# A change to a kernel

A Trainium2 kernel in raw Bass. Each change is traced through the code before it is run; then its result is given, and at the end why.

## The inputs

From the reference program:

~~~python
D_MODEL = 1024
BATCH = 1
SEQ = 512
DEPTH = 1
GRID_W = 64
CTX_LEN = 256
NORM_EPS = 1e-6
N_MOD = 6
NA_HEADS = 16
NA_HEAD_DIM = 64
NA_WIDTH = NA_HEADS * NA_HEAD_DIM
NA_KH = 8
NA_KW = 16
ROPE_BASE = 10000.0
SSD_WIDTH = 2 * D_MODEL
SSD_HEAD_DIM = 64
SSD_HEADS = SSD_WIDTH // SSD_HEAD_DIM
SSD_GROUPS = 4
SSD_STATE = 128
SSD_CONV = 5
SSD_CHUNK = 128
SSD_XBC = SSD_WIDTH + 2 * SSD_GROUPS * SSD_STATE
N_EXPERTS = 16
EXPERT_FF = 2048
EC_CAPACITY_FACTOR = 2
IN_COLS = 3 * NA_WIDTH + SSD_WIDTH + SSD_XBC + 2 * SSD_HEADS + 2 * D_MODEL
DEPTH_2 = 2
HEAD_DIM = 64
N_HEADS = D_MODEL // HEAD_DIM
N_HEADS_A = N_HEADS // 4
N_HEADS_B = N_HEADS // 4
N_HEADS_C = N_HEADS - N_HEADS_A - N_HEADS_B
WIDTH_A = N_HEADS_A * HEAD_DIM
WIDTH_B = N_HEADS_B * HEAD_DIM
WIDTH_C = N_HEADS_C * HEAD_DIM
DIFF_DIM = HEAD_DIM // 2
ROPE_THETA = 500000.0
ROPE_FRACTION = 4
Q_BLOCK = 128
MOBA_BLOCK = 256
MOBA_TOPK = 3
MOBA_Q_CHUNK = 32
SW_BLOCK = 128
CONV_WIDTH = 3
EPS = 1e-6
def setup_inputs(seed=0):
    out = dict(first_inputs(seed))
    for name, value in second_inputs(seed + 1).items():
        if name != "x":
            out[name + "_2"] = value
    return out
def setup_inputs(seed=0):
    import zlib
    import numpy as np
    out = dict(_drawn_inputs(seed))
    spreads = {}
    factors = {'norm_post_ffn': 7.358,
     'na_rpb': 8.0,
     'ssd_d_skip': 3.347,
     'g_mix_2': 3.477,
     'lambda_k1_2': 4.677,
     'lambda_q2_2': 3.232,
     'lambda_k2_2': 3.15,
     'g_diff_2': 5.768,
     'g_ffn_2': 3.087,
     'conv_b_2': 5.911,
     'g_final_2': 2.839}
    for name, (base, spread) in spreads.items():
        noise = np.random.default_rng([zlib.crc32(name.encode()), seed]).standard_normal(out[name].shape)
        drawn = base * np.exp(spread * noise) if base else spread * noise
        out[name] = jnp.asarray(drawn.astype(out[name].dtype))
    for name, factor in factors.items():
        out[name] = (out[name] * factor).astype(out[name].dtype)
    return out
~~~

## The kernel

This version passes the check below. Parts that the changes do not touch are left out, as marked.

~~~python
import itertools
import math
import numpy as np
import concourse.bass as bass
from concourse import mybir
from contextlib import ExitStack
F32 = mybir.dt.float32
I32 = mybir.dt.int32
ALU = mybir.AluOpType
ACT = mybir.ActivationFunctionType
AX = mybir.AxisListType
EPS = 1e-6
NEG = -1e30
MAGIC = 12582912.0
WSLOT = 2048
# ... lines 16 to 18 left out
    parts, at, n = [], {}, 0
# ... lines 20 to 22 left out
        at[name] = (n, n + a.shape[1])
# ... lines 24 to 26 left out
        at[group] = (sum(b - a for g, (a, b) in at.items() if len(g) == 1), n)
# ... lines 28 to 62 left out
class Marks:
    def __init__(self):
        self.at, self.count, self.final = {}, {}, False
    def restart(self):
        self.count, self.final = {}, True
    def up(self, sem, *keys, by=1):
        v = self.count.get(id(sem), 0) + by
        self.count[id(sem)] = v
        for k in keys:
            assert self.at.setdefault(k, (sem, v)) == (sem, v), k
        return sem, by
# ... lines 74 to 87 left out
class Pool:
    def __init__(self, bufs):
        self.bufs, self.place = bufs, {}
# ... lines 91 to 93 left out
    def take(self, key, among=None):
        free = [k for k in among or range(len(self.bufs)) if k not in self.held]
        k = min(free, key=lambda k: self.taken.get(k, k - 100))
        self.n += 1
        before, self.taken[k], self.user[k], self.place[key] = self.user.get(k), self.n, key, k
        return self.bufs[k], before
    def hold(self, *keys):
        self.held.update(self.place[key] for key in keys)
    def let(self, *keys):
        for key in keys:
# ... lines 104 to 106 left out
    def of(self, key):
        return self.bufs[self.place.get(key, 0)]
# ... lines 109 to 129 left out
def take(steps, n):
    for _ in range(n):
        next(steps)
        yield
# ... lines 134 to 139 left out
def build(nc, A, out):
    ctx = ExitStack()
    with ctx:
# ... lines 143 to 145 left out
        def S(name):
            if name not in sems:
                sems[name] = ctx.enter_context(nc.semaphore(name))
            return sems[name]
        M = Marks()
        up, at, now, mark = M.up, M.get, M.now, M.mark
        def sb(a, n):
            return arena[:, a:a + n]
        def r3(ap, n):
            return ap.rearrange("p (a b) -> p a b", b=n)
# ... lines 156 to 162 left out
        def place(n):
# ... lines 164 to 179 left out
        NW = 5
        WR = place(NW * WSLOT)
# ... lines 182 to 194 left out
        PALL, PA, PG = list(range(8)), [3, 4, 5, 6, 7], [0, 1, 2]
# ... lines 196 to 200 left out
        W = ring([WR[:, i * WSLOT:(i + 1) * WSLOT] for i in range(NW)])
        slots = list(range(NW))
        def sp_block(sp, key, nk, n, src):
            buf, before = W.take(key, slots)
            if before:
                sp.wait_ge(*at("wfree", before))
            sp.dma_start(r3(buf[:, 0:nk * n], n), src).then_inc(*up(S(f"w_in{W.place[key]}"), ("wfull", key), by=16))
        def sp_cols(sp, nm, src, rows, c0, n, r0=0):
# ... lines 209 to 216 left out
        def open_bank(pe, key, pool):
            bank, before = PS.take(key, pool)
            if before:
                pe.wait_ge(*at("free", before))
# ... lines 221 to 223 left out
        def pe_gemm(pe, nm, nkt, n, outs, stat, mov, pool, done):
            step = WSLOT // n
            for idx, i in enumerate(outs):
                b = open_bank(pe, (nm, i), pool)
                for kt in range(nkt):
                    if idx == 0 and kt % step == 0:
                        pe.wait_ge(*at("wfull", (nm, kt // step)))
                    w = wt(nm, kt, n)
                    l, r = stat(i, kt, w), mov(i, kt, w)
                    mm = pe.matmul(shaped(b, l, r), l, r, start=kt == 0, stop=kt == nkt - 1)
# ... lines 234 to 236 left out
                    if keys:
                        mm.then_inc(*up(S(done), *keys))
# ... lines 239 to 299 left out
        HALF = [slice(0, 512), slice(512, 1024)]
        def act_half_square(act, src, junk, acc, *keys):
# ... lines 302 to 305 left out
            act.activation(junk, src, ACT.Square, bias=0.0, scale=1.0 / 32, accum_out=acc).then_inc(*up(S("act_half"), *keys))
# ... lines 307 to 358 left out
        HT = r3(sb(BASE, 6144), 768)
# ... lines 360 to 385 left out
        def pe_ada_product(pe, chunk, half):
            a = ("ada", chunk, half)
            b = open_bank(pe, a, PALL)
            for kt in range(8):
                if kt % 4 == 0:
                    pe.wait_ge(*at("wfull", (a, kt // 4)))
                g = kt % 3
                mm = pe.matmul(b[32 * g:32 * g + 32, :], cv3[:, kt, :], wt(a, kt, 512), start=kt < 3, stop=kt > 4)
                if kt % 4 == 3:
                    mm.then_inc(*up(S("pe_ada"), ("wfree", (a, kt // 4)), ("full", a) if kt == 7 else ("half", a)))
# ... lines 396 to 399 left out
        def pe_ada_cols(pe, chunk, half, r):
            b = open_bank(pe, ("cols", chunk, half), PALL)
            pe.wait_ge(*at("ada_r", ("ada", chunk, half)))
            for i in range(4):
                mm = pe.matmul(b[:, 2 * i:2 * i + 2], r[0:96, i * 128:(i + 1) * 128], sel[0:96, :], start=True, stop=True)
            mm.then_inc(*up(S("pe_ada"), ("full", ("cols", chunk, half))))
# ... lines 406 to 448 left out
        def sp_vec(sp, groups, key):
            for col, r, ap, n in vec_src:
                if col in groups:
                    sp.dma_start(stage[r:r + n, col * 128:(col + 1) * 128], ap).then_inc(*up(S(f"vec_in{groups[0]}"), by=16))
            mark(key, S(f"vec_in{groups[0]}"))
        def sp_start(sp):
            sp_vec(sp, (0,), ("vec", 0))
            sp.dma_start(consts, csrc).then_inc(*up(S("consts_in"), ("consts",), by=16))
# ... lines 457 to 464 left out
        def act_square(act, nm, i, src):
# ... lines 466 to 468 left out
            act.activation(junk1, src, ACT.Square, bias=0.0, scale=1.0, accum_out=ssq_of[nm][0][:, i:i + 1]).then_inc(*up(S("act_sq"), ("sq", nm, i)))
        def act_scaled(act, nm, i, src, dst):
            act.activation(dst, src, ACT.Copy, bias=0.0, scale=ssq_of[nm][0][:, i:i + 1]).then_inc(*up(S("act_xn"), ("xn", nm, i)))
        def act_start(act):
            for i in range(4):
                act.dma_start(xin[:, i, :], xT[:, i, :]).then_inc(*up(S(f"x_in{i}"), ("x_in", i), by=16))
            act.dma_start(cin, A["ctx"].rearrange("a (t p) d -> p (a t) d", p=128)).then_inc(*up(S("c_in"), ("c_in",), by=16))
# ... lines 476 to 480 left out
            for i in (0, 1):
                act.wait_ge(*at("x_in", i))
# ... lines 483 to 506 left out
        def dve_scaled(dve, nm, i, src, dst):
            dve.tensor_scalar(dst, src, ssq_of[nm][0][:, i:i + 1], None, ALU.mult).then_inc(*up(S("dve_xn"), ("xn", nm, i)))
# ... lines 509 to 512 left out
        def dve_start(dve):
            dve_vec(dve, 0)
            for i in (2, 3):
                dve.wait_ge(*at("x_in", i))
# ... lines 517 to 570 left out
        def bufs(n, w):
# ... lines 572 to 581 left out
        BF = r3(bufs(1, 3072)[0], 768)
# ... lines 583 to 640 left out
        def act_ada_rest(act):
            act_ssd_rows(act)
            yield from idle(5)
            before = None
            for chunk, half in ADA_REST[4:]:
                c0 = chunk * 1024 + half * 512
                gi, nrm = (0, A["norm_post_mix"]) if chunk == 2 else (1, A["norm_post_ffn"])
                if before:
                    act.wait_ge(*at(*before))
                act.dma_start(ADB[2][0:1, :], A["b_ada"][:, c0:c0 + 512]).then_inc(*up(S("grow_in"), by=16))
                act.dma_start(ADB[3][0:1, :], nrm[:, half * 512:half * 512 + 512]).then_inc(*up(S("grow_in"), ("grow", chunk, half), by=16))
                act.wait_ge(*at("gam_row", chunk, half))
                before = ("gam", chunk, half)
                act.dma_start(gamD[gi:gi + 1, half * 512:half * 512 + 512], ADB[2][0:1, :]).then_inc(*up(S("gam_out"), before, by=16))
                yield
        def pe_conv(pe, nm, i, pool):
            for part, a, z in ((1, 0, 512), (2, 512, 768)):
                b = open_bank(pe, (nm, i, part), pool)
                for kt in range(8):
                    if i == 0 and part == 1 and kt % 4 == 0:
                        pe.wait_ge(*at("wfull", (nm, kt // 4)))
                    if nm == "BF" and i == 0:
                        pe.wait_ge(*at("HT", *(("x", kt) if part == 1 else ("c", kt // 2))))
                    mm = pe.matmul(b[:, 0:z - a], wt(nm, kt, 512)[:, i * 128:(i + 1) * 128], HT[:, kt, a:z], start=kt == 0, stop=kt == 7)
# ... lines 665 to 667 left out
                mm.then_inc(*up(S("pe_conv"), *keys))
# ... lines 669 to 724 left out
        def act_ssd_rows(act):
            wait_all(act, START_END)
            for d, ap in ((dtb[:, 0:32], A["ssd_dt_bias_fwd"]), (dtb[:, 32:64], A["ssd_dt_bias_bwd"]),
                          (nA[:, 0:32], A["ssd_a_log_fwd"]), (nA[:, 32:64], A["ssd_a_log_bwd"]), (dsk, A["ssd_d_skip"])):
                act.dma_start(d, bc1(ap)).then_inc(*up(S("rows_in"), by=16))
            mark(("rows",), S("rows_in"))
            for r in range(8):
                act.dma_start(bass.AP(rp.tensor, 7455 * r, [[59640, 16], [465, 16], [1, 465]]),
                              bass.AP(A["na_rpb"].tensor, 0, [[465, 16], [0, 16], [1, 465]])).then_inc(*up(S("rpb_out"), by=16))
# ... lines 734 to 744 left out
        def pe_dt(pe):
            b = open_bank(pe, "dt", PALL)
            pe.wait_ge(*at("wfull", ("dt", 0)))
            w = r3(W.of(("dt", 0))[:, 0:512], 64)
            for i in range(6):
                for kt in range(8):
                    mm = pe.matmul(b[:, i * 64:(i + 1) * 64], HT[:, kt, i * 128:(i + 1) * 128], w[:, kt, :], start=kt == 0, stop=kt == 7)
            mm.then_inc(*up(S("pe_dt"), ("full", "dt"), ("wfree", ("dt", 0))))
# ... lines 753 to 764 left out
        def act_dt(act):
# ... lines 766 to 783 left out
            act.dma_start(acsD, acT).then_inc(*up(S("acs_out"), ("acD",), by=16))
# ... lines 785 to 862 left out
        def act_proj(act, g):
            def silu(i):
                prev = ("tx", g, i - 2, 4) if i > 1 else ("tx", g - 1, i + 2, 4)
                before = [("full", prev)] if g or i > 1 else []
                if g == 0 and i == 1:
                    before = [("full", ("BF", 3, 2))]
# ... lines 869 to 971 left out
        def pe_second(pe, g, n, pool):
# ... lines 973 to 980 left out
            for h in range(4):
                hh = 4 * hq + h
                mm = pe.matmul(y[:, hh * 64:hh * 64 + 64], r3(rows_of(n_of(g, n), 0), 128)[:, h, :], xs2[g % 2][:, c, hh * 64:hh * 64 + 64], start=True, stop=True)
            mm.then_inc(*up(S("pe_y"), ("yd", g, c, hq)))
            if hq == 0:
                return
            for d, H_ in ((0, hf), (1, hb)):
                b = open_bank(pe, ("yo", g, c, d), pool)
                pe.wait_ge(*at("state", g, d))
                pe.matmul(b, CF[:, g, cs_], H_[:, c, :], start=True, stop=True).then_inc(*up(S("pe_y"), ("full", ("yo", g, c, d))))
# ... lines 991 to 1071 left out
        def act_finish(act, g, part):
            for i in (2 * part, 2 * part + 1):
# ... lines 1074 to 1079 left out
                if t == 11:
                    act.dma_start(dcon, dsrc).then_inc(*up(S("con_in"), ("dcon",), by=16))
                act.dma_start(yD[:, t, :], yTb[t % 2]).then_inc(*up(S(f"y_out{t % 2}"), ("yD", t), by=16))
# ... lines 1083 to 1233 left out
        def pe_att_2(pe, J, pool):
# ... lines 1235 to 1250 left out
            def values(i, u):
# ... lines 1252 to 1264 left out
                for n, (dst, lhs, rhs) in enumerate(steps):
                    for h in range(2):
                        mm = pe.matmul(dst(b[64 * h:64 * h + 64, :]), lhs(h), rhs(h), start=n == 0, stop=n == len(steps) - 1)
                mm.then_inc(*up(S("pe_value"), ("full", ("o2", J.id, p))))
# ... lines 1269 to 1388 left out
        def pe_rope_proj(pe, nm, i, src, key, pool):
            b = open_bank(pe, (key, "raw"), pool)
            if i == 0:
                pe.wait_ge(*at("wfull", (nm, 0)))
            for kt in range(8):
                mm = pe.matmul(b, wt(nm, kt, 256)[:, i * 128:(i + 1) * 128], src[:, kt, 0:512], start=kt == 0, stop=kt == 7)
# ... lines 1395 to 1403 left out
        def dve_rope(dve, key, tmp, sin, half, dests, before=()):
# ... lines 1405 to 1412 left out
            for k in before:
# ... lines 1414 to 1446 left out
        W.bufs += [sb(DSLOT + WSLOT * i, WSLOT) for i in range(4)] + [sb(PB + WSLOT * i, WSLOT) for i in range(4)]
        W.bufs += [sb(SB + 2048, WSLOT), sb(BASE + 4096, WSLOT), sb(SB + 11264, WSLOT), sb(SB + 11264 + WSLOT, WSLOT),
# ... lines 1449 to 1457 left out
        class Near:
# ... lines 1459 to 1481 left out
            def values(self, u):
# ... lines 1483 to 1486 left out
                for g in (3, 2, 1):
                    q0 = 3 - g
                    steps.append((lambda b, q0=q0: b[:, 128 * q0:128 * q0 + 256], left(g),
                                  lambda h, q0=q0: r3(sb(PT1[h] + 128 * q0, 1280), 640)[:, :, 0:128]))
                steps.append((lambda b: b[:, 384:512], left(0), pt(384, 128)))
                steps.append((lambda b: b[:, 0:128], left(0), pt(512, 128)))
# ... lines 1493 to 1500 left out
            def pool_tables(self, pool, i):
                if i % 4 == 3 and i < 31:
                    pool_near_edge(pool, i // 4 + 1)
                elif i % 4 == 0 and i:
                    pool_near_mid(pool, i // 4)
        NEAR = Near()
        def act_near_raw(act, p):
            for c in range(2):
                if p:
                    act.wait_ge(*at("near_tab", p - 1, c, 1))
                src = bass.AP(rp.tensor, (2 * p + c) * 59640 + 224, [[464, 128], [31, 8], [1, 32]])
                act.dma_start(r3(braw[c], 32), src).then_inc(*up(S("near_in"), by=16))
# ... lines 1513 to 1536 left out
        def sp_na_qk(sp, n):
            for nm, c0 in (("q", CQ), ("k", CK)):
                sp_cols(sp, (nm, n), A["w_in"], 1024, c0 + 256 * n, 256)
                yield from idle(2)
        def sp_na_v(sp, m):
            sp_cols(sp, ("v", m), A["w_in"], 1024, CV + 512 * m, 512)
            yield from idle(6)
        def pe_na_qk(pe, n, pool):
            for r in range(4):
                nm, i = ("qk"[r // 2], n), r % 2
                mm = pe_rope_proj(pe, nm, i, HT, ("na", n, r), pool)
                mm.then_inc(*up(S("pe_qk"), ("full", (("na", n, r), "raw")), *([("wfree", (nm, 0))] if r == 1 else [])))
                if r > 1:
                    b = open_bank(pe, ("kc", n, i), pool)
                    for kt in range(8):
                        mm = pe.matmul(b[:, 0:256], wt(nm, kt, 256)[:, i * 128:(i + 1) * 128], HT[:, kt, 512:768], start=kt == 0, stop=kt == 7)
                    mm.then_inc(*up(S("pe_qk"), ("full", ("kc", n, i)), *([("wfree", (nm, 0))] if r == 3 else [])))
# ... lines 1554 to 1610 left out
        def dve_na_qk(dve, n, after=None):
# ... lines 1612 to 1614 left out
            for r in range(4):
                if r:
                    dve_na_rope(dve, n, r - 1)
                elif after is not None:
# ... lines 1619 to 1637 left out
        def sp_gates(sp, nm, c0, half):
            sp_cols(sp, ("g", nm, half), A["w_in"], 1024, c0 + 512 * half, 512)
# ... lines 1640 to 1668 left out
        def act_branch_ssd(act):
            for half in range(2):
                for n, _ in enumerate(act_gates(act, "s", half)):
                    if half == 0 and n == 2:
                        wait_all(act, [*ROWS_END, ("full", ("s2", "na", last_unit(NEAR.units, 2), 1)), ("roped", ("na", 3, 3)), ("full", ("o2", "na", 3))])
                        for a, z, part in yT_parts:
                            act.dma_start(part, yD[:, a:z, :]).then_inc(*up(S("yT_in"), by=16))
# ... lines 1676 to 1735 left out
        def pe_out1(pe):
            for j in range(8):
                pe.wait_ge(*at("uT", j))
            def banks_of(i):
                return [[PS.place[(("wo1", h), i)]] for h in range(2)]
# ... lines 1741 to 1754 left out
        def act_out1(act):
            act.wait_ge(*at("branch_end"))
            act.dma_start(X, xT).then_inc(*up(S("X_io"), ("X_in",), by=16))
            for k in range(4):
                act.wait_ge(*at("gam", 2 if k < 2 else 5, k % 2))
            act.dma_start(gam1, gamD[0:1, :].rearrange("a n -> (a n)").partition_broadcast(128)).then_inc(*up(S("gain_in"), ("gam1",), by=16))
            act.dma_start(iota, fsrc).then_inc(*up(S("iota_in"), ("iota",), by=16))
            act.wait_ge(*at("wr0"))
            act.dma_start(r3(wr_, 32)[:, :, 0:16], A["w_router"].rearrange("(k p) e -> p k e", p=128)).then_inc(*up(S("wr_in"), ("wr",), by=16))
# ... lines 1764 to 1766 left out
            for i in range(4):
# ... lines 1768 to 1774 left out
                act.dma_start(xD[:, i, :], X[:, i, :]).then_inc(*up(S("X_io"), *([("X_out",)] if i == 3 else []), by=16))
            act_tile_cols(act, "r1", 3, 1, HTm, SC2, SH2)
        def dve_out1(dve):
            dve.wait_ge(*at("gam1"))
            dve.wait_ge(*at("X_in"))
            for i in range(4):
                for h in range(2):
                    key = (("wo1", h), i)
                    dve.wait_ge(*at("ms", "r1", h, i))
                    dve.tensor_tensor(mix[:, i % 2, HALF[h]], PS.of(key), gam1[:, HALF[h]], ALU.mult).then_inc(*up(S("dve_res"), ("mg", "r1", i, h)))
                dve_branch_root(dve, "r1", i)
                dve.wait_ge(*now(S("dve_res")))
                for h in range(2):
                    dve.scalar_tensor_tensor(out=X[:, i, HALF[h]], in0=mix[:, i % 2, HALF[h]], scalar=rm[:, i:i + 1], in1=X[:, i, HALF[h]], op0=ALU.mult,
# ... lines 1789 to 1816 left out
        def act_tables(act):
            act.wait_ge(*at("slot"))
            act.wait_ge(*at("xs", "r1", 3, 1))
            act.dma_start(inv2, A["consts"][:, at_["invb"][0]:at_["invb"][0] + 4]).then_inc(*up(S("pos_in"), by=16))
            act.dma_start(posi, A["positions"].rearrange("a n -> (a n)").partition_broadcast(128)).then_inc(*up(S("pos_in"), ("pos",), by=16))
            for i, nme in enumerate(("lambda_q1", "lambda_k1", "lambda_q2", "lambda_k2")):
                act.dma_start(lam4[:, i * 64:(i + 1) * 64], A[nme].rearrange("a n -> (a n)").partition_broadcast(128)).then_inc(
                    *up(S("lam_in"), ("lam_in", i), by=16))
            for h in range(2):
                for l in range(2):
                    act.dma_start(gd[64 * h:64 * h + 64, l:l + 1], A["g_diff"][l:l + 1, :].rearrange("l (f o) -> (l f) o", o=1)).then_inc(
                        *up(S("gd_in"), by=16))
# ... lines 1829 to 1887 left out
        def pe_logits(pe, i, pools):
# ... lines 1889 to 1894 left out
            for kt in range(8):
                g = kt % 4
                mm = pe.matmul(b[32 * g:32 * g + 32, 0:128], r3(wr_, 32)[:, kt, :], HTm[:, kt, i * 128:(i + 1) * 128], start=kt < 4, stop=kt > 3)
            mm.then_inc(*up(S("pe_router"), ("full", ("lgr", i))))
# ... lines 1899 to 1912 left out
        def pe_router(pe):
# ... lines 1914 to 1924 left out
            for i in range(3):
                mm = pe.matmul(b[:, 16 * i + 16:64], ones, rep(taken[:, 16 * i:16 * i + 16], 3 - i), start=False, stop=i == 2)
            mm.then_inc(*up(S("pe_router"), ("full", "slot")))
# ... lines 1928 to 1978 left out
        def pe_gather(pe, m, parts=(0, 1)):
            for q_ in parts:
                b = open_bank(pe, ("xg", m, q_), PALL)
                a, z = GATHER[q_]
                for kt in range(a, z):
                    for i in range(4):
# ... lines 1985 to 1988 left out
                        mm = pe.matmul(b[:, (kt - a) * 128:(kt - a + 1) * 128], h2[:, i, kt * 128:(kt + 1) * 128], Pb[:, i, :], start=i == 0, stop=i == 3)
                mm.then_inc(*up(S("pe_xg"), ("full", ("xg", m, q_))))
# ... lines 1991 to 2009 left out
        def pe_scatter(pe, m):
            pe.wait_ge(*at("PTm", m))
            pe.wait_ge(*at("yo", m, 0))
            pe.wait_ge(*at("yo", m, 1))
            for i in range(4):
                for n in range(2):
                    b = open_bank(pe, ("sc", m, i, n), PALL)
                    pe.matmul(b, PTm[m % 2][:, i * 128:(i + 1) * 128], yob[:, n * 512:n * 512 + 512], start=True, stop=True).then_inc(
                        *up(S("pe_sc"), ("full", ("sc", m, i, n))))
# ... lines 2019 to 2029 left out
        def dve_scatter(dve, m):
            for i in range(4):
                for n in range(2):
                    key, d = ("sc", m, i, n), moe[:, i, n * 512:n * 512 + 512]
                    dve.wait_ge(*at("full", key))
                    if m:
                        t = dve.tensor_tensor(d, PS.of(key), d, ALU.add)
                    else:
                        t = dve.tensor_copy(d, PS.of(key))
                    t.then_inc(*up(S("dve_sc"), ("free", key), ("moe", m, i, n)))
        def sp_once(sp, n):
            if n == 0:
                slots[:] = range(NW, NW + 8)
            elif n == 8:
                slots[:] = range(NW)
            elif n == 13:
                for h in range(2):
                    sp.wait_ge(*at("full", (("wo1", h), 3)))
                slots[:] = [NW + 8]
            elif n == 14:
                wait_all(sp, [("X", "r1", 3, 1), ("yx", "r1", 3)])
                slots[:] = [NW + 9]
            elif n == 15:
                slots[:] = [NW + 14]
            elif n == 16:
                sp.wait_ge(*at("X_out"))
                wait_all(sp, [("xn", "r1", 3, 0), ("xn", "r1", 3, 1)])
                slots[:] = [NW + 12, NW + 13]
            elif n == 18:
                sp.wait_ge(*at("full", ("h2", 3, 1)))
                slots[:] = [NW + 10, NW + 11]
            elif n == 20:
                slots[:] = range(NW + 8)
# ... lines 2063 to 2068 stand in the diff
            blocks = itertools.count()
            def block(key, src, r0, c0):
                if m == 0:
                    sp_once(sp, next(blocks))
                sp_block(sp, key, 2, 1024, src[r0:r0 + 256, c0:c0 + 1024].rearrange("(k p) n -> p k n", p=128))
            for s in range(2):
                for wn, w in (("g", A["w_exp_gate"]), ("u", A["w_exp_up"])):
# ... lines 2076 to 2087 stand in the diff
                    kt = 2 * kb + k
                    for n in range(2):
                        for j in range(2):
                            w = W.of((names[j], kb))[:, k * 1024 + n * 512:k * 1024 + n * 512 + 512]
                            mm = pe.matmul(banks[n][64 * j:64 * j + 64, :], lhs[:, kt, 64 * j:64 * j + 64], w, start=kt == 0, stop=kt == 2 * nkb - 1)
                            keys = [("wfree", (names[j], kb))] if k and n else []
                            if kt == 2 * nkb - 1 and j:
                                keys.append(("full", (key, n)))
# ... lines 2096 to 2101 stand in the diff
                pe_turn(pe, ("hidT", m, s, n), PALL, [r3(hidb[s][:, n * 512 + kb * 256:n * 512 + kb * 256 + 256], 2)[:, :, k] for kb in range(2) for k in range(2)], "pe_turn")
        def pe_experts(pe, m):
            pe.wait_ge(*at("xgs", m, 0 if m else "a"))
            for s in range(2):
                for wn in ("g", "u"):
                    for kb in pe_pair(pe, [("e", m, s, wn, j) for j in range(2)], 4, xgb, ("hid", m, s, wn)):
                        if s == 0 and wn == "g" and kb < 2 and m == 0:
                            pe_gather(pe, 0, (1 if kb else "b",))
                            pe.wait_ge(*at("xgs", 0, 1 if kb else "b"))
                        elif s == 0 and wn == "g" and kb == 1:
# ... lines 2112 to 2118 stand in the diff
            for kb in pe_pair(pe, [("d", m, j) for j in range(2)], 8, hidT, ("yo", m)):
                if kb == 1:
                    pe_hidden_turn(pe, m, 1)
                if kb == 3:
                    for n in range(2):
# ... lines 2124 to 2130 stand in the diff
                for n in range(2):
                    act.wait_ge(*at("full", (("hid", m, s, "g"), n)))
                    act.activation(hidb[s][:, n * 512:n * 512 + 512], PS.of((("hid", m, s, "g"), n)), ACT.Silu, bias=0.0, scale=1.0).then_inc(
                        *up(S("act_hid"), ("free", (("hid", m, s, "g"), n)), ("silu", m, s, n)))
            if m == 1:
                for n in range(4):
                    act_sines(act, n)
            if m < 7:
                act_gather(act, m + 1)
            if m == 6:
                act.dma_start(gam2, gamD[1:2, :].rearrange("a n -> (a n)").partition_broadcast(128)).then_inc(*up(S("gain_in"), ("gam2",), by=16))
            if m == 7:
                act_X_back(act)
            for n in range(1 if m == 7 else 2):
                key = (("yo", m), n)
                act.wait_ge(*at("full", key))
                act.activation(yob[:, n * 512:n * 512 + 512], PS.of(key), ACT.Copy, bias=0.0, scale=1.0).then_inc(
                    *up(S("act_yo"), ("free", key), ("yo", m, n)))
        def dve_hidden(dve, m, s):
            for n in range(2):
                key = (("hid", m, s, "u"), n)
                d = hidb[s][:, n * 512:n * 512 + 512]
                dve.wait_ge(*at("full", key))
                dve.wait_ge(*at("silu", m, s, n))
                dve.tensor_tensor(d, d, PS.of(key), ALU.mult).then_inc(*up(S("dve_hid"), ("free", key), ("hid", m, s, n)))
        def dve_hidden_turn(dve, m, s):
            for n in range(2):
                key = ("hidT", m, s, n)
                dve.wait_ge(*at("full", key))
                dve.tensor_copy(hidT[:, 8 * s + 4 * n:8 * s + 4 * n + 4, :], r3(PS.of(key), 128)).then_inc(*up(S("dve_hid"), ("free", key), key))
# ... lines 2161 to 2170 stand in the diff
                for n in range(4):
                    dve_angles(dve, n)
                dve_lambdas(dve)
            if m < 7:
                dve_gather(dve, m + 1)
            else:
                key = (("yo", 7), 1)
                dve.wait_ge(*at("full", key))
                dve.tensor_copy(yob[:, 512:1024], PS.of(key)).then_inc(*up(S("dve_hid"), ("free", key), ("yo", 7, 1)))
        gam2 = sb(SB + 4096, 1024)
        junkm = [hidb[0][:, HALF[h]] for h in range(2)]
        def pe_moe_end(pe):
            for n in range(2):
                pe.wait_ge(*at("yo", 7, n))
            pe.wait_ge(*at("PTm", 7))
            pe_last_scatter(pe, range(3))
            pe_last_sums(pe, (3,), PALL)
            pe_last_scatter(pe, (3,))
        def act_moe_end(act):
            act.dma_start(gcon, gsrc).then_inc(*up(S("con_in"), ("gcon",), by=16))
            act.preload_act_table_set(LNEXP)
            for i in range(6):
                if i < 4:
                    for n in range(2):
                        act.wait_ge(*at("full", ("sc", 7, i, n)))
                        act_branch_half(act, "r2", n, i, PS.of(("sc", 7, i, n)), junkm)
                if i > 1:
                    act_tile_cols(act, "r2", i - 2, 1, HT2, attn_scale(0), None)
                if 0 < i < 5:
                    act_tile_sums(act, "r2", X, i - 1, junkm)
                    act_tile_rows(act, "r2", X, i - 1, h2)
        def dve_moe_end(dve):
            def gained(i):
                for h in range(2):
                    key = ("sc", 7, i, h)
                    dve.wait_ge(*at("ms", "r2", h, i))
                    dve.tensor_tensor(moe[:, i, HALF[h]], PS.of(key), gam2[:, HALF[h]], ALU.mult).then_inc(*up(S("dve_res"), ("free", key)))
            def added(i):
# ... lines 2209 to 2211 left out
                for h in range(2):
                    dve.scalar_tensor_tensor(out=X[:, i, HALF[h]], in0=moe[:, i, HALF[h]], scalar=rm[:, i:i + 1], in1=X[:, i, HALF[h]], op0=ALU.mult,
# ... lines 2214 to 2230 left out
        for k in range(2):
            sets2.append((r3(sb(o, 1024), 512), r3(sb(o + 1024, 1024), 512), r3(sb(o + 2048, 1024), 256)))
# ... lines 2233 to 2274 left out
        def pe_qk_2(pe, L, n, pool):
            for r in range(4):
                nm, i = (("q2", "k2")[r // 2], L, n), r % 2
                mm = pe_rope_proj(pe, nm, i, HT2, rope2(L, n, r), pool)
                mm.then_inc(*up(S("pe_qk"), ("full", (rope2(L, n, r), "raw")), *([("wfree", (nm, 0))] if i else [])))
# ... lines 2280 to 2285 left out
        def dve_rope_2(dve, L, n, r):
            _, sin, half = ROPES[GROUPS[n][3]]
            before = [("full", ("s2", L, last_unit(CAUSAL[L].units, n - 2), 1))] if n > 1 else []
            dve_rope(dve, rope2(L, n, r), tmp2[r % 2], sin, half, [(sets2[n % 2][r // 2][:, r % 2, :], lambda t: t)], before)
# ... lines 2290 to 2393 left out
        CAUSAL = [Causal(L) for L in range(2)]
# ... lines 2395 to 2405 left out
        def dve_out_2(dve, L):
            for half in range(2):
                for i in range(4):
                    key, d = (("wo", L, 0, half), i), X[:, i, HALF[half]]
# ... lines 2410 to 2412 left out
        def pe_last_out_2(pe, L):
            for j in (6, 7):
                pe.wait_ge(*at("oT2", L, j))
            for i in range(4):
                for half in range(2):
                    nm = ("wo", L, 6, half)
                    b = open_bank(pe, (nm, i), PALL)
                    if i == 0:
                        pe.wait_ge(*at("wfull", (nm, 0)))
                    for kt in range(2):
                        mm = pe.matmul(b, oT2[:, 6 + kt, i * 128:(i + 1) * 128], wt(nm, kt, 512), start=kt == 0, stop=kt == 1)
                    mm.then_inc(*up(S("pe_out2"), ("full", (nm, i)), *([("wfree", (nm, 0))] if i == 3 else [])))
# ... lines 2425 to 2436 left out
        def dve_last_out_2(dve, L):
            nm = ("f", L)
            for i in range(6):
                if i < 4:
                    for half in range(2):
                        key, d = (("wo", L, 6, half), i), X[:, i, HALF[half]]
# ... lines 2443 to 2454 left out
        def sp_mlp(sp, L):
            Wu = A["w_up_2"][L]
            for s in range(11):
                for kg in range(2):
                    key = (("up", L, s), kg)
                    buf, before = W.take(key, slots)
                    if before:
                        sp.wait_ge(*at("wfree", before))
                    for v in range(2):
                        sp.dma_start(r3(buf, 512)[:, :, 256 * v:256 * v + 256],
                                     Wu[kg * 512:kg * 512 + 512, 2816 * v + 256 * s:2816 * v + 256 * s + 256].rearrange("(k p) n -> p k n", p=128)).then_inc(
                            *up(S(f"w_in{W.place[key]}"), ("wfull", key) if v else ("whalf", key), by=16))
            for half in range(2):
                sp_cols(sp, ("dn", L, half), A["w_down_2"][L], 2816, 512 * half, 512)
        def pe_mlp(pe, L):
# ... lines 2470 to 2473 left out
            banks = [open_bank(pe, (nm, i), PALL) for i in range(4)]
            for g in range(6):
                nk = 4 if g < 5 else 2
                pe.wait_ge(*at("wfull", (nm, g)))
                for a in range(4 * g + nk - 2, 4 * g + nk):
                    pe.wait_ge(*at("act", L, a))
                for i in range(4):
                    for kt in range(4 * g, 4 * g + nk):
                        mm = pe.matmul(banks[i], actT[:, kt, i * 128:(i + 1) * 128], wt(nm, kt, 512), start=kt == 0, stop=kt == 21)
                    keys = [("full", (nm, i))] if g == 5 else []
                    if i == 3:
                        keys.append(("wfree", (nm, g)))
                    if keys:
                        mm.then_inc(*up(S("pe_down"), *keys))
# ... lines 2488 to 2501 left out
        def pe_up_product(pe, L, p, k, b, *keys):
            for kt in range(4):
                mm = pe.matmul(b, q_weight(L, p, k, kt), q_tokens(k, kt), start=kt == 0, stop=kt == 3)
            if keys:
                mm.then_inc(*up(S("pe_up"), *keys))
        def pe_up_quad(pe, L, p):
# ... lines 2508 to 2510 left out
            pe.wait_ge(*at("wfull", (("up", L, s), 0)))
            pe_up_product(pe, L, p, 1, b[:, left], ("full", ("u1", L, p)))
            b = open_bank(pe, ("u26", L, p), PALL)
            pe.wait_ge(*at("wfull", (("up", L, s), 1)))
# ... lines 2515 to 2527 left out
            pe_up_product(pe, L, p, 3, b[:, right], ("full", ("u73", L, p)), *([("wfree", (("up", L, s), h)) for h in range(2)] if v else []))
        def pe_up_first(pe, L):
            nm = ("up", L, 0)
            banks = [open_bank(pe, (nm, i), PALL) for i in range(4)]
            for t in range(2):
                for i in range(4):
                    if t == 0 and 0 < i < 3:
                        pe_tile_turn(pe, ("f", L), i + 1, xnb, (PALL, PALL))
                    for kt in range(8):
                        if i == 0 and kt % 4 == 0:
                            if t == 0:
                                pe.wait_ge(*at("wfull", (nm, kt // 4)))
                            for x in (2 * t, 2 * t + 1):
                                pe.wait_ge(*at("HT", ("f", L), x, kt // 4))
                        mm = pe.matmul(banks[i][:, 256 * t:256 * t + 256], wt(nm, kt, 512)[:, i * 128:(i + 1) * 128], HT2[:, kt, 256 * t:256 * t + 256],
                                       start=kt == 0, stop=kt == 7)
                        keys = [("wfree", (nm, kt // 4))] if t and i == 3 and kt % 4 == 3 else []
                        if t and kt == 7:
                            keys.append(("full", (nm, i)))
                        if keys:
                            mm.then_inc(*up(S("pe_up"), *keys))
        def pe_down_tile(pe, L, i):
            nm = ("dn", L, 1)
            b = open_bank(pe, (nm, i), PALL)
            for kt in range(22):
                if i == 0 and kt % 4 == 0:
                    pe.wait_ge(*at("wfull", (nm, kt // 4)))
                mm = pe.matmul(b, actT[:, kt, i * 128:(i + 1) * 128], wt(nm, kt, 512), start=kt == 0, stop=kt == 21)
                keys = [("full", (nm, i))] if kt == 21 else []
                if i == 3 and (kt % 4 == 3 or kt == 21):
                    keys.append(("wfree", (nm, kt // 4)))
                if keys:
                    mm.then_inc(*up(S("pe_down"), *keys))
# ... lines 2561 to 2655 left out
        def dve_quad_sum(dve, L, p, k):
            s, v = QUADS[p]
            nm, q, d = ("up", L, s), QT[p % 2], S("dve_quad")
            left = [r3(W.of((nm, h)), 512)[:, :, 256 * v:256 * v + 128] for h in range(2)]
            right = [r3(W.of((nm, h)), 512)[:, :, 256 * v + 128:256 * v + 256] for h in range(2)]
            q1, q2, q3, q4 = (q[:, 4 * t:4 * t + 4, :] for t in range(4))
            if k == 5:
                for h in range(2):
                    dve.wait_ge(*at("wfull", (nm, h)))
# ... lines 2665 to 2667 left out
            elif k == 7:
                dve.tensor_tensor(q3, right[1], right[0], ALU.subtract).then_inc(*up(d, ("Q", L, p, 7)))
            elif k == 6:
# ... lines 2671 to 2688 left out
        def dve_down(dve, L, half, i, nm):
            key, d = (("dn", L, half), i), X[:, i, HALF[half]]
# ... lines 2691 to 2729 left out
        def act_end(act):
            act.wait_ge(*at("full", ("u73", 1, len(QUADS) - 1)))
            act.dma_start(gf, A["g_final"].partition_broadcast(128)).then_inc(*up(S("gain_in"), ("gf",), by=16))
# ... lines 2733 to 2736 left out
        def dve_end(dve):
            for i in range(4):
                dve_down(dve, 1, 0, i, "end")
            for i in range(4):
# ... lines 2741 to 2744 left out
                for h in range(2):
                    dve.scalar_tensor_tensor(out=ob[:, i, HALF[h]], in0=X[:, i, HALF[h]], scalar=col(rx, i), in1=gf[:, HALF[h]], op0=ALU.mult,
                                             op1=ALU.mult).then_inc(*up(S("dve_ob"), ("ob", i, h)))
        def sp_end(sp):
            for i in range(4):
                for h in range(2):
                    sp.wait_ge(*at("ob", i, h))
                    sp.dma_start(out[0, i * 128:(i + 1) * 128, HALF[h]], ob[:, i, HALF[h]]).then_inc(*up(S("out_done"), ("out", i, h), by=16))
            sp.wait_ge(*at("out", 3, 1))
        PLAN0 = (([1, 1, 1, 0, 0] + [1, 0] * 5) * 3 + [1, 1, 1, 0, 0] + [1, 1, 1, 0, 1, 0, 1, 0, 1, 0])
        def sp_program(sp):
            slots[:] = range(NW)
# ... lines 2757 to 2769 left out
            slots[:] = [*range(NW), NW + 2, NW + 3]
# ... lines 2771 to 2778 left out
        def pe_program(pe):
            pe_start(pe)
            weave(pe_bc(pe), pe_ada_rest(pe), 1)
            banks = PALL[:]
            proj = pe_proj(pe, 0, banks)
            weave(take(proj, 5), pe_dt(pe), 0.5, 1.0)
            banks[:] = PG1
# ... lines 2786 to 2788 left out
            pace(pe_att_2(pe, NEAR, PA), chain(filler, take(V0, 2), pe_finish_last(pe, PG), V0, pe_na_v(pe, 1, PG), pe_na_qk(pe, 2, PG), pe_na_qk(pe, 3, PG), pe_branch_ssd(pe, PG)), PLAN1)
# ... lines 2790 to 2808 left out
        def act_program(act):
# ... lines 2810 to 2812 left out
            weave(take(proj, 5), act_dt(act), 0.5, 1.0)
# ... lines 2814 to 2817 left out
            act.dma_start(ncon, nsrc).then_inc(*up(S("near_in"), by=16))
# ... lines 2819 to 2821 left out
            pace(act_att_2(act, NEAR), chain(filler, take(V0, 2), act_finish_last(act), V0, act_na_v(act, 1), act_na_qk(act, 2), act_na_qk(act, 3), act_branch_ssd(act)), PLAN1)
# ... lines 2823 to 2913 left out
    arrays, A = {}, {}
    consts, at = shape_constants()
# ... lines 2916 to 2920 left out
        A[_NAMES.get(name, name)] = nc.dram_tensor(f"in_{name}_dram", a.shape, mybir.dt.from_np(a.dtype), kind="ExternalInput").ap()
# ... lines 2922 to 2926 left out
~~~

## The check

Each version is built for the chip and then run in the instruction-level simulator with its race detector on. The run must end, and the outputs must be finite and agree with the reference within bounds. A version can fail by a data race, a semaphore race, a deadlock, NaN or inf, wrong values, a read of memory that it has not written, or a refusal by the build. The simulator fills memory that was never written with NaN and refuses most reads of bytes that still belong to an earlier tile.

## Change 1, to the kernel above

~~~diff
--- before.py
+++ after.py
@@ -2063,6 +2063,8 @@
         def act_X_back(act):
             for key in ((("e", 0, 1, "g", 0), 0), (("e", 0, 1, "g", 1), 0), (("d", 7, 0), 7)):
                 act.wait_ge(*at("wfull" if key[0][0] == "d" else "wfree", key))
+            for j in range(2):
+                act.wait_ge(*at("first_half", j))
             for i in range(4):
                 act.dma_start(X[:, i, :], xD[:, i, :]).then_inc(*up(S(f"x_in{i}"), ("X_back", i), by=16))
         def sp_experts(sp, m):
@@ -2076,12 +2078,30 @@
                     for kb in range(4):
                         for j in range(2):
                             block((("e", m, s, wn, j), kb), w[2 * m + j], kb * 256, s * 1024)
-            for kb in range(8):
+            for kb in range(8 if m < 7 else 7):
                 for j in range(2):
                     sp_block(sp, (("d", m, j), kb), 1, 2048, A["w_exp_down"][2 * m + j][kb * 256:kb * 256 + 256, :].rearrange("(p k) n -> p (k n)", k=2).unsqueeze(1))
+            if m == 7:
+                sp_last_halves(sp)
+        def sp_last_halves(sp):
+            bufs = []
+            for j in range(2):
+                buf, before = W.take((("d", 7, j), 7), slots)
+                sp.wait_ge(*at("wfree", before))
+                bufs.append(r3(buf, 1024))
+            for n in range(2):
+                for j in range(2):
+                    src = A["w_exp_down"][14 + j][1792:2048, HALF[n]].rearrange("(p k) n -> p k n", k=2)
+                    if n:
+                        sp.dma_start(bufs[j][:, :, HALF[1]], src).then_inc(*up(S(f"w_in{W.place[(('d', 7, j), 7)]}"), ("wfull", (("d", 7, j), 7)), by=16))
+                    else:
+                        sp.dma_start(bufs[j][:, :, HALF[0]], src).then_inc(*up(S(f"x_in{j}"), ("first_half", j), by=16))
         def pe_pair(pe, names, nkb, lhs, key):
             banks = [open_bank(pe, (key, n), PALL) for n in range(2)]
             for kb in range(nkb):
+                if (key, kb) == (("yo", 7), 7):
+                    pe_last_products(pe, banks, lhs)
+                    return
                 for j in range(2):
                     pe.wait_ge(*at("wfull", (names[j], kb)))
                 for k in range(2):
@@ -2096,6 +2116,17 @@
                             if keys:
                                 mm.then_inc(*up(S("pe_pair"), *keys))
                 yield kb
+        def pe_last_products(pe, banks, lhs):
+            for n in range(2):
+                for j in range(2):
+                    pe.wait_ge(*(at("wfull", (("d", 7, j), 7)) if n else at("first_half", j)))
+                for k in range(2):
+                    for j in range(2):
+                        w = r3(W.of((("d", 7, j), 7)), 1024)[:, k, HALF[n]]
+                        mm = pe.matmul(banks[n][64 * j:64 * j + 64, :], lhs[:, 14 + k, 64 * j:64 * j + 64], w, start=False, stop=k == 1)
+                        keys = ([("wfree", (("d", 7, j), 7))] if k and n else []) + ([("full", (("yo", 7), n))] if k and j else [])
+                        if keys:
+                            mm.then_inc(*up(S("pe_pair"), *keys))
         def pe_hidden_turn(pe, m, s):
             for n in range(2):
                 pe.wait_ge(*at("hid", m, s, n))
@@ -2112,7 +2143,9 @@
                             pe.wait_ge(*at("xgs", m, 1))
                     if s and wn == "g":
                         pe_hidden_turn(pe, m, 0)
-            if m:
+                    elif wn == "g" and m == 7:
+                        pe_scatter(pe, 6)
+            if 0 < m < 7:
                 pe_scatter(pe, m - 1)
             for n in range(2):
                 pe.wait_ge(*at("hidT", m, 0, n))
@@ -2124,7 +2157,7 @@
                         pe.wait_ge(*at("hidT", m, 1, n))
                 if kb == 5 and m < 7:
                     pe_gather(pe, m + 1)
-                elif kb == 5:
+                elif kb == 3 and m == 7:
                     pe_last_sums(pe, range(3), [k for k in PALL if k not in [PS.place[(("yo", 7), n)] for n in range(2)]])
         def act_experts(act, m):
             for s in range(2):
@@ -2161,10 +2194,12 @@
         def dve_experts(dve, m):
             if m < 7:
                 dve_places(dve, m + 1)
+            else:
+                dve_scatter(dve, 6)
             dve_hidden(dve, m, 0)
             dve_hidden_turn(dve, m, 0)
             dve_hidden(dve, m, 1)
-            if m:
+            if 0 < m < 7:
                 dve_scatter(dve, m - 1)
             dve_hidden_turn(dve, m, 1)
             if m == 1:
~~~

### Trace

**Step 1. Hunks in order.**
- `act_X_back` gains waits on `("first_half", 0)` and `("first_half", 1)` before its four X loads, which increment `x_in0` to `x_in3`.
- `sp_experts` at m = 7 stops the down loop at kb = 6. `sp_last_halves` takes the two kb = 7 slots and sends four half loads. Semaphores: `x_in0`, `x_in1` for the first halves and `w_in{slot}` for the second.
- `pe_pair` for `("yo", 7)` at kb = 7 goes to `pe_last_products`, which runs column half 0 and then half 1.
- `pe_experts` issues `pe_scatter(pe, 6)` after the s = 0 gate pair of m = 7, instead of after the loops.
- `pe_last_sums` moves from kb = 5 to kb = 3 at m = 7.
- `dve_experts` at m = 7 runs `dve_scatter(dve, 6)` first.

**Step 2. Layout of the half loads.** The old block read `"(p k) n -> p (k n)"` with k = 2 over 256 rows, so a slot holds k = 0 in columns 0..1023 and k = 1 in 1024..2047. The new source is rows 1792..2047, 512 columns, as `p k n` = 128 × 2 × 512. The destination `r3(buf, 1024)[:, :, HALF[n]]` is also 128 × 2 × 512, with k at a step of 1024. Old PE operand: `k * 1024 + n * 512`; new one: `r3(...,1024)[:, k, HALF[n]]`. These are the same bytes. Expert index 14 + j equals 2·7 + j. The layout closes on these lines.

**Step 3. Slots.** Is a slot overwritten too early? Both takes occur in the order j = 0, 1, as the removed trip did, and each is followed by `sp.wait_ge(*at("wfree", before))`. With 13 slots in rotation a previous user exists, so `before` is not None. The old tenant's last reader carries that mark. Closed.

**Step 4. Products.** For n = 0 the order is (k,j) = (0,0), (0,1), (1,0), (1,1), with `lhs[:, 14 + k, ...]`, so kt = 14 and 15. `start=False` continues the groups that kt = 0 opened in `banks[n]`, rows 64j to 64j+63. `full` for n comes at k = 1, j = 1. `wfree` comes at k = 1, n = 1 for each j. Only half 0 of each slot is read before `wfull` is awaited, provided `first_half` is a valid mark. Each bank receives exactly one last pair of k terms per j. Arithmetic is unchanged.

**Step 5. What value does `first_half` carry?** `Marks.up` computes `v = self.count.get(id(sem), 0) + by` when Python traces the instruction, and stores `(sem, v)` under the key. `S(name)` returns one semaphore per name. So `S("x_in0")` in `sp_last_halves` is the semaphore that ACT already uses in two places: `act_start` (`("x_in", 0)`) and `act_X_back` (`("X_back", 0)`). Three increments of 16 now exist on it: two from ACT, one from SP.

The values are handed out in tracing order. `sp_program(sp)` and `act_program(act)` are separate functions, each taking its own engine; the printed ACT body calls `weave` and `pace` as plain statements, and these weave ACT generators among themselves only. The lines that call the programs are left out, so both orders are taken.

**Step 6. SP traced before ACT.** The counter of `x_in0` starts at 0 in the pass:
- `("first_half", 0)` = 16,
- `("x_in", 0)` = 32,
- `("X_back", 0)` = 48.

At run time the first arrival is the load in `act_start`, which takes `x_in0` to 16. Next in `act_start`, for i = 0, 1, ACT runs `act.wait_ge(*at("x_in", i))`, that is, `x_in0 >= 32`. The missing 16 can come only from SP's `first_half` or ACT's `X_back`. `X_back` is later on ACT's own queue. `first_half` stands behind `sp.wait_ge(*at("wfree", before))` for expert 7's blocks, which PE frees only in its expert-7 products. These come after PE has consumed results such as `("hid", ...)` and `("xgs", ...)`, which need ACT's `("silu", m, s, n)`, issued after ACT's start. ACT waits for SP, SP for PE, PE for ACT: a cycle at the start of the kernel.

**Step 7. ACT traced before SP.** Now:
- `("x_in", 0)` = 16,
- `("X_back", 0)` = 32,
- `("first_half", 0)` = 48.

The start passes at 16. At m = 7 SP's first half brings `x_in0` to 32. ACT reaches `act.wait_ge(*at("first_half", 0))`, that is, `x_in0 >= 48`. The remaining 16 is ACT's own `X_back` load, which stands after this wait in `act_X_back`. ACT waits for itself. PE also waits for 48 in `pe_last_products` at n = 0. Nothing else printed increments `x_in0`. Stuck again. `x_in1` behaves alike.

**Step 8. Does any order give the intended 16, 32, 48?** It needs ACT's start, then SP's tail, then ACT's `X_back` in tracing order. That splits ACT's program around SP's, and a body traced in one go cannot do this. A second pass after `restart()` does not help: it clears `count`, and the assert in `up` demands the same `(sem, v)` for a key, so both passes agree. The Trainium skill's page on DMA adds that a semaphore climbs as each engine's part lands and only the full count means completion; it offers no way to tell increments of one semaphore apart.

**Step 9. Remaining places.** `pe_scatter(pe, 6)` waits for `("PTm", 6)` and `("yo", 6, n)`, both produced before expert 7's hidden products need DVE. DVE's `dve_scatter(dve, 6)` comes first in its m = 7 turn and waits only for `("full", ("sc", 6, i, n))`, so the orders on PE and DVE match. `yob` is rewritten for m = 7 only after `("full", (("yo", 7), n))`, later on PE than the scatter's reads. At kb = 3 `pe_last_sums` keeps off the two open `yo` banks; its body is left out.

**Step 10. Weighing.** The layout, slots, products and scatter order close. The shared `x_in0` and `x_in1` do not: in whichever order the two engine programs are traced, one ACT wait asks for a count that can only be reached after that wait passes. This is certain on every schedule and is met before any value could go wrong; a semaphore-race report on the mixed increments is the lesser possibility. The forecast is a deadlock.

Verdict before the run: it deadlocks (chance of passing: 6 in 100).

### Result

The version deadlocked.

~~~text
DeadlockException: Deadlock detected!
simulate(): machine quiescent with 31 timeline(s) still parked — deadlock:
  core 0 I-11742: parked on SemWait { wait: SyncWait { sync_type: semaphore, id: 154, ant_name: Some("act_rs"), wait_mode: sem_ge_imm, wait_value: Some(2), wait_reg: None }, receive_overhead_ns: 7 }
  core 0 I-1287: parked on SemWait { wait: SyncWait { sync_type: semaphore, id: 209, ant_name: Some("dve_ada"), wait_mode: sem_ge_imm, wait_value: Some(1), wait_reg: None }, receive_overhead_ns: 29 }
[cut]
~~~

## Trying a fix

Step 6 found it: `x_in0` asks 32 at the start. The cut message fits: `act_rs` at 2 and `dve_ada` at 1 are small counts, likely early ones. First halves need semaphores incremented by SP alone; `w_in{NW + 8}` and `w_in{NW + 9}` exist and are idle.

~~~diff
--- before.py
+++ after.py
@@ -2096,5 +2096,5 @@
                         sp.dma_start(bufs[j][:, :, HALF[1]], src).then_inc(*up(S(f"w_in{W.place[(('d', 7, j), 7)]}"), ("wfull", (("d", 7, j), 7)), by=16))
                     else:
-                        sp.dma_start(bufs[j][:, :, HALF[0]], src).then_inc(*up(S(f"x_in{j}"), ("first_half", j), by=16))
+                        sp.dma_start(bufs[j][:, :, HALF[0]], src).then_inc(*up(S(f"w_in{NW + 8 + j}"), ("first_half", j), by=16))
         def pe_pair(pe, names, nkb, lhs, key):
             banks = [open_bank(pe, (key, n), PALL) for n in range(2)]
~~~

`x_in0` and `x_in1` return to ACT alone, so the start waits for 16. The new semaphores last served blocks 13 and 14 of expert 0, which PE awaited long before SP issues the halves; no new semaphore is allocated. Remaining risks are a left-out later load on those two slots, and a fault in the moved scatter or `pe_last_sums` that the early stop hid. The printed orders make both less likely than a pass. Chance of passing: 83 in 100.

The patched version passed the check.

The pass confirms that sharing `x_in0` and `x_in1` stopped the kernel; the patched version was not run on a chip. It cures the fault and gives up nothing of the change. The two `first_half` waits in `act_X_back` stay, though X's semaphores no longer need them; dropping them is untested. That the borrowed slots' semaphores are idle is partly a guess at left-out lines.

## Why change 1 failed

A mark's value counts increments in traced order, so every increment traced earlier must be able to arrive without help from the wait; the rule comes from `Marks.up`. Before the change the printed increments of `x_in0` and `x_in1` were all ACT's, so tracing order was issue order. A chip's engine would wait on the same unreachable count, though the failing version was not run on a chip.

The trace in hindsight. Steps 5 and 6 decided it: the values 16, 32, 48 recount correctly, and the small counts in the message favour step 6's order over step 7's. Step 8's account of `restart()` and of the assert in `up` agrees with the printed `Marks`; whether a second pass is run stands in left-out lines, and the arithmetic does not depend on it. Step 6's dependence of SP's tail on ACT's start rests partly on left-out bodies. Step 9's statement of when `("PTm", 6)` is produced is not supported by the printed lines, since its producer is left out. The patched version keeps the layout, slots, products and moved scatter of steps 2 to 4 and 9, so those doubts are settled together for the simulator.

To carry over. When a new DMA reuses a semaphore whose wait values are counted at trace time, check for each wait that every increment it counts can arrive before the wait passes, and that every increment it does not count is ordered after the wait or after the increments it counts. Issuing all the DMAs from one queue does not by itself order their completions.
